# Intra-chunk attention of the GLA mixer: both scan directions merged into one masked tile, with a GpSimd pass over the diagonal

A Trainium2 kernel in raw Bass, reviewed for correctness before it was run.

## The reference

~~~python
import jax, jax.numpy as jnp
from jax import lax
import numpy as np
D_MODEL = 1024
BATCH = 1
SEQ = 128
DEPTH = 1
DEC_BATCH = 1
DEC_SEQ = 512
PAST_LEN = 128
GRID_W = 64
D_MIX = D_MODEL
GLA_HEADS = 4
GLA_WIDTH = D_MIX // 2
GLA_DV = GLA_WIDTH // GLA_HEADS
GLA_DK = GLA_DV // 2
GLA_LOWRANK = 16
GLA_GATE_NORM = 16.0
GLA_CHUNK = 64
SGU_WIDTH = D_MIX - GLA_WIDTH
SGU_GROUPS = 4
SGU_CH = SGU_WIDTH // SGU_GROUPS
SGU_CHUNK = 128
N_EXPERTS = 16
EC_CAPACITY_FACTOR = 2
D_EXPERT = 2048
EPS = 1e-6
QK_W = GLA_HEADS * GLA_DK
OFF_Q = 0
OFF_K = OFF_Q + QK_W
OFF_V = OFF_K + QK_W
OFF_G = OFF_V + GLA_WIDTH
OFF_AF = OFF_G + GLA_WIDTH
OFF_AB = OFF_AF + GLA_LOWRANK
OFF_U = OFF_AB + GLA_LOWRANK
OFF_SV = OFF_U + SGU_WIDTH
D_IN = OFF_SV + SGU_WIDTH
kernel_name = "hybrid_gla_sgu_ecmoe_diffusion_step"
def rmsnorm(x, w):
    xf = x.astype(jnp.float32)
    y = xf * lax.rsqrt(jnp.mean(xf * xf, axis=-1, keepdims=True) + EPS)
    return (y * w.astype(jnp.float32)).astype(x.dtype)
def grid_sincos(n_tokens, dtype):
    rows = n_tokens // GRID_W
    r = jnp.broadcast_to(jnp.arange(rows, dtype=jnp.float32)[:, None], (rows, GRID_W)).reshape(-1)
    col = jnp.broadcast_to(jnp.arange(GRID_W, dtype=jnp.float32)[None, :], (rows, GRID_W)).reshape(-1)
    nf = D_MODEL // 4
    omega = 1.0 / (10000.0 ** (jnp.arange(nf, dtype=jnp.float32) / nf))
    def emb(p):
        a = p[:, None] * omega[None, :]
        return jnp.concatenate([jnp.sin(a), jnp.cos(a)], axis=-1)
    return jnp.concatenate([emb(r), emb(col)], axis=-1).astype(dtype)
def gla_chunked(q, k, v, log_a, s0):
    b, T, H, DK = q.shape
    DV = v.shape[-1]
    n = T // GLA_CHUNK
    f32 = jnp.float32
    q = q.astype(f32).reshape(b, n, GLA_CHUNK, H, DK)
    k = k.astype(f32).reshape(b, n, GLA_CHUNK, H, DK)
    v32 = v.astype(f32).reshape(b, n, GLA_CHUNK, H, DV)
    cum = jnp.cumsum(log_a.astype(f32).reshape(b, n, GLA_CHUNK, H, DK), axis=2)
    qe = q * jnp.exp(cum)
    ke = k * jnp.exp(-cum)
    mask = jnp.tril(jnp.ones((GLA_CHUNK, GLA_CHUNK), dtype=bool))
    att = jnp.einsum('bnihd,bnjhd->bnhij', qe, ke)
    att = jnp.where(mask[None, None, None], att, 0.0)
    o_intra = jnp.einsum('bnhij,bnjhe->bnihe', att, v32)
    last = cum[:, :, -1]
    kd = k * jnp.exp(last[:, :, None] - cum)
    ds = jnp.einsum('bnjhd,bnjhe->bnhde', kd, v32)
    def step(S, inp):
        dec, d = inp
        return dec[..., None] * S + d, S
    s_fin, s_starts = lax.scan(step, s0.astype(f32),
                               (jnp.moveaxis(jnp.exp(last), 1, 0), jnp.moveaxis(ds, 1, 0)))
    o_inter = jnp.einsum('bnihd,nbhde->bnihe', qe, s_starts)
    out = (o_intra + o_inter).reshape(b, T, H, DV)
    return out.astype(v.dtype), s_fin.astype(v.dtype)
def sgu_chunked(u_in, v_in, norm_w, ws, bs):
    b, T, _ = u_in.shape
    u = jax.nn.gelu(u_in)
    v = rmsnorm(jax.nn.gelu(v_in).reshape(b, T, SGU_GROUPS, SGU_CH), norm_w.reshape(SGU_GROUPS, SGU_CH))
    v = v.reshape(b, T // SGU_CHUNK, SGU_CHUNK, SGU_GROUPS, SGU_CH)
    vm = jnp.einsum('gpq,bnqgc->bnpgc', ws, v) + bs.T[None, None, :, :, None]
    return u * vm.reshape(b, T, SGU_WIDTH)
def ec_moe(x, router_w, w1, w3, w2):
    b, T, D = x.shape
    N = b * T
    xf = x.reshape(N, D)
    probs = jax.nn.softmax(jnp.matmul(xf.astype(jnp.float32), router_w.astype(jnp.float32)), axis=-1)
    cap = EC_CAPACITY_FACTOR * N // N_EXPERTS
    gates, idx = lax.top_k(probs.T, cap)
    xe = xf[idx]
    h = jax.nn.silu(jnp.einsum('ecd,edf->ecf', xe, w1)) * jnp.einsum('ecd,edf->ecf', xe, w3)
    ye = jnp.einsum('ecf,efd->ecd', h, w2) * gates[..., None].astype(x.dtype)
    out = jnp.zeros_like(xf).at[idx.reshape(-1)].add(ye.reshape(-1, D))
    return out.reshape(b, T, D)
def trunk_layer(x, mod, s0_f, s0_b, norm1_w, w_in, wa2_f, ba_f, wa2_b, ba_b, gla_norm_w,
                sgu_norm_w, sgu_ws, sgu_bs, w_out, norm2_w, router_w, w1, w3, w2):
    b, T, _ = x.shape
    shift1, scale1, gate1, shift2, scale2, gate2 = jnp.split(mod[:, None, :].astype(x.dtype), 6, axis=-1)
    h = rmsnorm(x, norm1_w) * (1.0 + scale1) + shift1
    p = jnp.matmul(h, w_in)
    q = p[..., OFF_Q:OFF_Q + QK_W].reshape(b, T, GLA_HEADS, GLA_DK) * (GLA_DK ** -0.5)
    k = p[..., OFF_K:OFF_K + QK_W].reshape(b, T, GLA_HEADS, GLA_DK)
    v = p[..., OFF_V:OFF_V + GLA_WIDTH].reshape(b, T, GLA_HEADS, GLA_DV)
    g = p[..., OFF_G:OFF_G + GLA_WIDTH]
    la_f = jax.nn.log_sigmoid((jnp.matmul(p[..., OFF_AF:OFF_AF + GLA_LOWRANK], wa2_f) + ba_f).astype(jnp.float32)) / GLA_GATE_NORM
    la_b = jax.nn.log_sigmoid((jnp.matmul(p[..., OFF_AB:OFF_AB + GLA_LOWRANK], wa2_b) + ba_b).astype(jnp.float32)) / GLA_GATE_NORM
    la_f = la_f.reshape(b, T, GLA_HEADS, GLA_DK)
    la_b = la_b.reshape(b, T, GLA_HEADS, GLA_DK)
    o_f, s_f = gla_chunked(q, k, v, la_f, s0_f)
    o_b, s_b = gla_chunked(jnp.flip(q, 1), jnp.flip(k, 1), jnp.flip(v, 1), jnp.flip(la_b, 1), s0_b)
    o = rmsnorm(o_f + jnp.flip(o_b, 1), gla_norm_w).reshape(b, T, GLA_WIDTH) * jax.nn.silu(g)
    s = sgu_chunked(p[..., OFF_U:OFF_U + SGU_WIDTH], p[..., OFF_SV:OFF_SV + SGU_WIDTH], sgu_norm_w, sgu_ws, sgu_bs)
    x = x + gate1 * jnp.matmul(jnp.concatenate([o, s], axis=-1), w_out)
    h2 = rmsnorm(x, norm2_w) * (1.0 + scale2) + shift2
    x = x + gate2 * ec_moe(h2, router_w, w1, w3, w2)
    return x, s_f, s_b
def setup_inputs(seed: int = 0) -> dict:
    key = jax.random.key(seed)
    ks = jax.random.split(key, 32)
    f32 = jnp.float32
    nrm = lambda i, shape, s: jax.random.normal(ks[i], shape, f32) * s
    st_shape = (DEC_BATCH, DEPTH, GLA_HEADS, GLA_DK, GLA_DV)
    return {
        "x_prompt": nrm(0, (BATCH, SEQ, D_MODEL), 1.0),
        "x_sample": nrm(1, (DEC_BATCH, DEC_SEQ, D_MODEL), 1.0),
        "state_gla_fwd": nrm(2, st_shape, 0.5),
        "state_gla_bwd": nrm(3, st_shape, 0.5),
        "c": nrm(4, (DEC_BATCH, D_MODEL), 1.0),
        "c_ctx": nrm(5, (D_MODEL,), 1.0),
        "ada_w": nrm(6, (DEPTH, D_MODEL, 6 * D_MODEL), 0.5 * D_MODEL ** -0.5),
        "ada_b": nrm(7, (DEPTH, 6 * D_MODEL), 0.02),
        "norm1_w": 1.0 + nrm(8, (DEPTH, D_MODEL), 0.02),
        "w_in": nrm(9, (DEPTH, D_MODEL, D_IN), D_MODEL ** -0.5),
        "gla_wa2_f": nrm(10, (DEPTH, GLA_LOWRANK, QK_W), GLA_LOWRANK ** -0.5),
        "gla_ba_f": nrm(11, (DEPTH, QK_W), 0.1),
        "gla_wa2_b": nrm(12, (DEPTH, GLA_LOWRANK, QK_W), GLA_LOWRANK ** -0.5),
        "gla_ba_b": nrm(13, (DEPTH, QK_W), 0.1),
        "gla_norm_w": 1.0 + nrm(14, (DEPTH, GLA_DV), 0.02),
        "sgu_norm_w": 1.0 + nrm(15, (DEPTH, SGU_WIDTH), 0.02),
        "sgu_ws": nrm(16, (DEPTH, SGU_GROUPS, SGU_CHUNK, SGU_CHUNK), SGU_CHUNK ** -0.5),
        "sgu_bs": 1.0 + nrm(17, (DEPTH, SGU_GROUPS, SGU_CHUNK), 0.02),
        "w_out": nrm(18, (DEPTH, D_MIX, D_MODEL), D_MIX ** -0.5),
        "norm2_w": 1.0 + nrm(19, (DEPTH, D_MODEL), 0.02),
        "router_w": nrm(20, (DEPTH, D_MODEL, N_EXPERTS), D_MODEL ** -0.5),
        "exp_w1": nrm(21, (DEPTH, N_EXPERTS, D_MODEL, D_EXPERT), D_MODEL ** -0.5),
        "exp_w3": nrm(22, (DEPTH, N_EXPERTS, D_MODEL, D_EXPERT), D_MODEL ** -0.5),
        "exp_w2": nrm(23, (DEPTH, N_EXPERTS, D_EXPERT, D_MODEL), D_EXPERT ** -0.5),
        "final_norm_w": 1.0 + nrm(24, (D_MODEL,), 0.02),
    }
def reference(x_prompt, x_sample, state_gla_fwd, state_gla_bwd, c, c_ctx, ada_w, ada_b, norm1_w, w_in,
              gla_wa2_f, gla_ba_f, gla_wa2_b, gla_ba_b, gla_norm_w, sgu_norm_w, sgu_ws, sgu_bs, w_out,
              norm2_w, router_w, exp_w1, exp_w3, exp_w2, final_norm_w):
    def layer_params(l):
        return (norm1_w[l], w_in[l], gla_wa2_f[l], gla_ba_f[l], gla_wa2_b[l], gla_ba_b[l], gla_norm_w[l],
                sgu_norm_w[l], sgu_ws[l], sgu_bs[l], w_out[l], norm2_w[l], router_w[l],
                exp_w1[l], exp_w3[l], exp_w2[l])
    xp = x_prompt
    zero_state = jnp.zeros((xp.shape[0], GLA_HEADS, GLA_DK, GLA_DV), xp.dtype)
    ctx_f, ctx_b = [], []
    for l in range(DEPTH):
        mod_ctx = (jnp.matmul(jax.nn.silu(c_ctx), ada_w[l]) + ada_b[l])[None, :]
        xp, s_f, s_b = trunk_layer(xp, mod_ctx, zero_state, zero_state, *layer_params(l))
        ctx_f.append(s_f)
        ctx_b.append(s_b)
    y_prompt = rmsnorm(xp, final_norm_w)
    new_state_gla_fwd = jnp.stack(ctx_f, axis=1)
    new_state_gla_bwd = jnp.stack(ctx_b, axis=1)
    xs = x_sample + grid_sincos(x_sample.shape[1], x_sample.dtype)[None]
    for l in range(DEPTH):
        mod = jnp.matmul(jax.nn.silu(c), ada_w[l]) + ada_b[l]
        xs, _, _ = trunk_layer(xs, mod, state_gla_fwd[:, l], state_gla_bwd[:, l], *layer_params(l))
    y_sample = rmsnorm(xs, final_norm_w)
    return (y_prompt, y_sample, new_state_gla_fwd, new_state_gla_bwd)
_drawn_inputs = setup_inputs
def setup_inputs(seed=0):
    import zlib
    import numpy as np
    out = dict(_drawn_inputs(seed))
    spreads = {}
    factors = {'state_gla_fwd': 8.0,
     'state_gla_bwd': 8.0,
     'gla_norm_w': 8.0,
     'sgu_norm_w': 8.0,
     'sgu_bs': 8.0,
     'norm2_w': 8.0,
     'final_norm_w': 2.873}
    for name, (base, spread) in spreads.items():
        noise = np.random.default_rng([zlib.crc32(name.encode()), seed]).standard_normal(out[name].shape)
        drawn = base * np.exp(spread * noise) if base else spread * noise
        out[name] = __import__('jax').numpy.asarray(drawn.astype(out[name].dtype))
    for name, factor in factors.items():
        out[name] = (out[name] * factor).astype(out[name].dtype)
    return out
~~~

## The kernel before

This version passed the check below.

Parts that the change does not touch are left out, as marked.

~~~python
from contextlib import ExitStack
import numpy as np
import concourse.bass as bass
from concourse import mybir
ALU = mybir.AluOpType
ACT = mybir.ActivationFunctionType
F32 = mybir.dt.float32
I32 = mybir.dt.int32
U32 = mybir.dt.uint32
AX_X = mybir.AxisListType.X
P = 128
D = 1024
KT = D // P
SAMPLE, PROMPT = 512, 128
TILES = (SAMPLE + PROMPT) // P
ST = SAMPLE // P
TOK = SAMPLE + PROMPT
HEADS, DK, DV = 4, 64, 128
CH = 64
CHUNKS = TOK // CH
SCH = SAMPLE // CH
LOWRANK = 16
GATE_NORM = 16.0
GROUPS = 4
EXPERTS = 16
FE = 2048
CAP_S, CAP_P = 2 * SAMPLE // EXPERTS, 2 * PROMPT // EXPERTS
SLOTS = CAP_S + CAP_P
GRID_W = 64
EPS = 1e-6
LAST = EXPERTS - 1
COL_QK, COL_V, COL_G, COL_A, COL_U, COL_SV = 0, 512, 1024, 1536, 1568, 2080
BANKS = 8
ADA_ORDER = [0, 2, 1, 3] + list(range(4, 12))
CHUNK_F = 4096
RING = 6
TRUNK_RING = 3
V_ADAB, V_C, V_CCTX, V_N1, V_BS, V_BA, V_GLAW, V_ROWS = 0, 48, 56, 64, 72, 76, 80, 81
SHIFT1, SCALE1, GATE1, SHIFT2, SCALE2, GATE2 = 0, 8, 16, 24, 32, 40
def shape_constants():
    j = np.arange(P)[:, None]
    i = np.arange(P)[None, :]
    same = (j // CH) == (i // CH)
    ident = np.eye(P, dtype=np.float32)
    fwd = (same & (j <= i)).astype(np.float32)
    bwd = (same & (j >= i)).astype(np.float32)
    keep = np.broadcast_to((np.arange(TOK) % CH != 0).astype(np.float32), (P, TOK))
    table = np.concatenate([ident, fwd, bwd, keep], axis=1).astype(np.float32)
    nf = D // 4
    omega = (1.0 / (np.float32(10000.0) ** (np.arange(nf, dtype=np.float32) / np.float32(nf)))).astype(np.float32)
    def emb(n):
        a = np.arange(n, dtype=np.float32)[:, None] * omega[None, :]
        return np.concatenate([np.sin(a), np.cos(a)], axis=-1).astype(np.float32)
    return table, emb(SAMPLE // GRID_W), emb(GRID_W)
FIRST_KT, LATE_KT = (0, 1, 2, 3), (4, 5, 6, 7)
PLACED = {("out", ST, 0): 0, ("out", ST, 1): 1, ("pS",): 2, ("adaR", 11): 3, ("g2", 0): 4, ("g2", 2): 5, ("slotsS",): 7,
          ("adaT", 11): 6, ("g2", 1): 2, ("g2", 3): 3, ("XS", 0): 4, ("XS", 1): 7, ("hT", ST, 0): 5,
          ("hT", ST, 1): 6, ("logit", ST): 4, ("pP",): 7, ("slots",): 5, ("XP",): 6}
def job_numbers():
    names = [("posC",)] + [("posR", t) for t in range(ST)] + [("vec",)]
    names += [("adaR", 0)] + [("xT", k) for k in LATE_KT] + [("xTp", h) for h in range(2)]
    names += [("adaR", 2), ("adaT", 0)] + [("xT", k) for k in FIRST_KT] + [("adaT", 2)]
    names += [("qkS", m) for m in range(4)] + [("adaR", 1), ("adaT", 1), ("adaR", 3), ("adaT", 3)]
    names += [("qkP",), ("adaR", 4), ("wsT",)]
# ... lines 65 to 68 left out
    names += [("u", t) for t in range(TILES)]
    names += [(name, t) for t in range(2) for name in ("attF", "attB")] + [("g1", qd) for qd in range(4)]
    names += [("adaT", 6), ("adaR", 7)]
    names += [("sv", 0), ("sv", 1), ("mix", 0), ("o", 0)] + [(name, t - i) for t in range(2, TILES) for i, name in enumerate(("sv", "mix"))]
    names += [("adaT", 7), ("adaR", 8), ("adaR", 9), ("mix", ST)] + [("adaT", 8), ("adaT", 9), ("bias_two",), ("mT", 0, 0), ("mT", 0, 1), ("bias",)]
    for t in range(2, TILES + 1):
        if t < TILES:
            names += [("attF", t), ("attB", t)]
        names += [("o", t - 1), ("out", t - 2, 0)]
        names += [("adaR", 10)] * (t == 3) + [("adaT", 10)] * (t == 4)
# ... lines 79 to 88 left out
    for name in names:
        bank = PLACED.get(name)
        if bank is None:
            bank, turn = turn % BANKS, turn + 1
        numbers[name] = in_bank[bank] * BANKS + bank
        in_bank[bank] += 1
    return numbers, in_bank
JOB, TRUNK_IN_BANK = job_numbers()
ROLES = [["R1_0"], ["R3_0"], ["R1_1"], ["R3_1"], ["R1_2"], ["R3_2"], ["Y_A"], ["Y_B"]]
ROLE_BANK = {role: b for b, roles in enumerate(ROLES) for role in roles}
# ... lines 99 to 101 left out
OUT_ORDER = [ST] + list(range(ST))
PART = 32
PADDED = 3 * PART
PARTS = 3
EXPERT_CHUNKS = [(which, k2) for k2 in range(KT // 2) for which in range(2)]
ADA = [("ada", 512 * c) for c in range(12)]
EXTRA = ("first", "second")
TRUNK_CHUNKS = [(ADA[0], 0), (ADA[2], 1), (("in", COL_QK), 2), (ADA[1], "first"), (ADA[3], "second"), (ADA[4], 0), (("in", COL_V), 1),
                (ADA[5], 2), (("in", COL_G), 0), (ADA[6], 1), (("in", COL_U), 2), (ADA[7], 0), (("in", COL_SV), 1), (ADA[8], 2),
                (ADA[9], 0), (("out", 0), 1), (("out", 512), 2), (ADA[10], 0), (ADA[11], 0)]
CHUNK_OF = {c: n for n, (c, slot) in enumerate(TRUNK_CHUNKS)}
CHUNK_SLOT = [slot for c, slot in TRUNK_CHUNKS]
def loads_up_to(n):
    return CHUNK_SLOT[:n + 1].count(CHUNK_SLOT[n])
def chunk_before(slot, n):
    before = [i for i in range(n) if CHUNK_SLOT[i] == slot]
    return before[-1] if before else None
EXPERT_SLOT = [3, 4, 5, 0, 1, 2]
LOADS_BEFORE = [CHUNK_SLOT.count(s) for s in range(RING)]
EXPERT_LOADS = 12
def trunk_kernel(nc, x_prompt, x_sample, s0_f, s0_b, c, c_ctx, ada_w, ada_b, norm1_w, w_in, wa2_f, ba_f,
                 wa2_b, ba_b, gla_norm_w, sgu_norm_w, sgu_ws, sgu_bs, w_out, norm2_w, router_w, w1, w3, w2,
                 final_norm_w, table, pos_row, pos_col, y_prompt, y_sample, new_f, new_b):
    with ExitStack() as ctx:
        def sb(name, cols):
            return ctx.enter_context(nc.sbuf_tensor(name, [P, cols], F32))
        def sem(name):
            return ctx.enter_context(nc.semaphore(name))
        ring = sb("ring", RING * CHUNK_F)
        consts = sb("consts", 3 * P + TOK)
        ident = consts[:, 0:P]
        mask_f = consts[:, P:2 * P].bitcast(I32)
        mask_b = consts[:, 2 * P:3 * P].bitcast(I32)
        keep = consts[:, 3 * P:3 * P + TOK]
        vecs = sb("vecs", 96)
# ... lines 137 to 142 left out
        amp1 = sb("amp1", 2 * KT)[:].rearrange("p (k w) -> p k w", w=2)
        amp2 = sb("amp2", 2 * KT)[:].rearrange("p (k w) -> p k w", w=2)
        router = sb("router", KT * EXPERTS)[:].rearrange("p (k e) -> p k e", e=EXPERTS)
        bias_rows = sb("bias_rows", 2 * EXPERTS)[:].rearrange("p (w e) -> p w e", w=2)
        router_amp = sb("router_amp", 2 * KT * EXPERTS)[:].rearrange("p (w k e) -> p w k e", w=2, e=EXPERTS)
        x = sb("x", TILES * D)[:].rearrange("p (t d) -> p t d", t=TILES)
        feat = sb("feat", TILES * D)
        hT = feat[:].rearrange("p (k n) -> p k n", k=KT)
        xn2 = feat[:].rearrange("p (t d) -> p t d", t=TILES)
        probs = sb("probs", TILES * EXPERTS)[:].rearrange("p (t e) -> p t e", t=TILES)
        stats = sb("stats", 160)
        logits = sb("logits", TILES * EXPERTS)[:].rearrange("p (t e) -> p t e", t=TILES)
        chunk_decay = sb("chunk_decay", HEADS * CHUNKS)[:].rearrange("p (h n) -> p h n", h=HEADS)
        up = TRUNK_RING * CHUNK_F
        q = ring[:, up:up + 2560].rearrange("p (h n) -> p h n", h=HEADS)
        k = ring[:, up + 2560:up + 5120].rearrange("p (h n) -> p h n", h=HEADS)
        v = ring[:, up + 5120:up + 7680].rearrange("p (t n) -> p t n", t=TILES)
        g = ring[:, up + 7680:up + 10240].rearrange("p (t n) -> p t n", t=TILES)
        att = ring[:, up + 10240:up + 12288].rearrange("p (b d h n) -> p b d h n", b=2, d=2, h=HEADS)
        extra = {"first": ring[:, up + 4096:up + 8192], "second": ring[:, up + 8192:up + 12288]}
        pos_r = ring[0:SAMPLE // GRID_W, up:up + 512]
        pos_c = ring[0:GRID_W, up + 512:up + 1024]
        both = sb("both", 15872)
        z = both[:, 0:2560]
        cum = both[:, 2560:5120]
        rem = both[:, 5120:7680]
        states = both[:, 0:5120].rearrange("p (n h e) -> p n h e", n=CHUNKS, h=HEADS)
        xn = both[:, 0:5120].rearrange("p (t d) -> p t d", t=TILES)
        gate1_rows = both[:, 5120:7168].rearrange("p (w d) -> p w d", w=2)
        kd = both[:, 7680:10240].rearrange("p (t h d) -> p t h d", t=TILES, h=HEADS)
        a_up = both[:, 7680:8192].rearrange("p (h n) -> p h n", h=HEADS)
        aT = both[:, 8192:8832]
        w_a = both[:, 8832:9088].rearrange("p (k n) -> p k n", k=KT)
        vec_rows = both[:, 9088:9216]
        ws = both[:, 9216:9728].rearrange("p (g n) -> p g n", g=GROUPS)
        o_tok = both[:, 7680:8704].rearrange("p (b n) -> p b n", b=2)
        o_sq = both[:, 8704:9216]
# ... lines 180 to 224 left out
        psum = ctx.enter_context(nc.psum_tensor("psum", [P, BANKS, 512], F32))
        xn2_dram = nc.dram_tensor("xn2_dram", [TOK, D], F32, kind="Internal").ap()
        acc_dram = nc.dram_tensor("acc_dram", [TOK, D], F32, kind="Internal").ap()
# ... lines 228 to 251 left out
        xq_turned = sem("xq_turned")
        xe_ready = sem("xe_ready")
        vecs2_loaded = sem("vecs2_loaded")
        sel_ready = sem("sel_ready")
        slots_ready = sem("slots_ready")
        ident_loaded = sem("ident_loaded")
        consts_loaded = sem("consts_loaded")
        vecs_loaded = sem("vecs_loaded")
        ws_loaded = sem("ws_loaded")
        x_loaded = [sem(f"x_loaded{t}") for t in range(TILES)]
        pos_loaded = sem("pos_loaded")
        wa_zeroed = sem("wa_zeroed")
        wa_loaded = sem("wa_loaded")
        router_loaded = sem("router_loaded")
        sguw_loaded = sem("sguw_loaded")
        s0_loaded = sem("s0_loaded")
        final_loaded = sem("final_loaded")
        pool_zeroed = sem("pool_zeroed")
        vec_step = sem("vec_step")
        act_step = sem("act_step")
        vec_expert_step = sem("vec_expert_step")
        vec_final_step = sem("vec_final_step")
        silu_c_ready = sem("silu_c_ready")
        x_pos_ready = sem("x_pos_ready")
        x_squared = sem("x_squared")
        x_recip = sem("x_recip")
        x_rs = sem("x_rs")
        xn_ready = sem("xn_ready")
        mod_ready = sem("mod_ready")
        hs_act = sem("hs_act")
        hs_dve = sem("hs_dve")
        hp_act = sem("hp_act")
        hp_dve = sem("hp_dve")
        z_ln = sem("z_ln")
        cum_ready = sem("cum_ready")
        rem_ready = sem("rem_ready")
        exp_cum = sem("exp_cum")
# ... lines 289 to 344 left out
        def chunk(slot):
            return ring[:, slot * CHUNK_F:(slot + 1) * CHUNK_F]
        def wait_trunk_chunk(pe, n):
            slot = CHUNK_SLOT[n]
# ... lines 349 to 357 left out
        def wait_trunk_chunk_read(sp, n):
            name, col = TRUNK_CHUNKS[n][0]
            if name == "ada":
                wait_filled(sp, JOB["adaR", col // 512])
            elif name == "in":
                last = {COL_QK: ("qkP",), COL_V: ("v", TILES - 1), COL_G: ("g", TILES - 1),
                        COL_U: ("u", TILES - 1), COL_SV: ("sv", TILES - 1)}[col]
# ... lines 365 to 367 left out
        def wait_expert_chunk_read(sp, m, expert):
            back, m = (1, m + EXPERT_LOADS) if m < 0 else (0, m)
            when = expert - back
            if m < 6:
                sp.wait_ge(w13_read, m + 1 + when * 6)
            elif m < 8:
                wait_role_filled(sp, ("R1_2", "R3_2")[m - 6], when)
            elif m < 11:
                sp.wait_ge(w2_read, m - 7 + when * 3)
            else:
# ... lines 378 to 389 left out
        def _(sp):
# ... lines 391 to 397 left out
            for n, ((name, col), slot) in enumerate(TRUNK_CHUNKS):
# ... lines 399 to 401 left out
                if n == 5:
                    sp.dma_start(qk_slot[:, 4:8, :], qk_second).then_inc(slot_loaded[2], 16)
                if slot not in EXTRA and chunk_before(slot, n) is not None:
                    wait_trunk_chunk_read(sp, chunk_before(slot, n))
                src = {"ada": ada_k, "in": in_k, "out": out_k}[name][:, :, col:col + 512]
# ... lines 407 to 460 left out
            sp.wait_ge(last_saved, 32)
        @block.gpsimd
        def _(pool):
            nc.gpsimd.memset(silu_c, 0.0).then_inc(silu_c_zeroed, 1)
            nc.gpsimd.memset(a_up, 0.0).then_inc(wa_zeroed, 1)
            pool.wait_ge(wa_zeroed, 1)
            pool.wait_ge(mod_ready, 2)
            for gr in range(4):
                lo = gr * PART
                pool.dma_start(a_up[lo:lo + LOWRANK, :, 0:DK], wa2_f[0].rearrange("r (h n) -> r h n", n=DK)).then_inc(wa_loaded, 16)
                pool.dma_start(a_up[lo + LOWRANK:lo + 2 * LOWRANK, :, DK:P], wa2_b[0].rearrange("r (h n) -> r h n", n=DK))\
                    .then_inc(wa_loaded, 16)
            pool.dma_start(w_a, in_k[:, :, COL_A:COL_A + 2 * LOWRANK]).then_inc(wa_loaded, 16)
            pool.dma_start(router, router_w[0].rearrange("(p k) e -> p k e", k=KT)).then_inc(router_loaded, 16)
            for i, src in enumerate((norm2_w[0], ada_b[0, 128 * SHIFT2:128 * SHIFT2 + D], ada_b[0, 128 * SCALE2:128 * SCALE2 + D])):
                pool.dma_start(vecs2[:, i, :], src.rearrange("(p k) -> p k", k=KT)).then_inc(vecs2_loaded, 16)
            pool.dma_start(sgu_w, sgu_norm_w.to_broadcast([P, 512])).then_inc(sguw_loaded, 16)
            wait_filled(pool, JOB["adaR", 3])
            nc.gpsimd.memset(att, 0.0).then_inc(pool_zeroed, 1)
            def save_rows(t):
                pool.wait_ge(x1_ready, t + 1)
                pool.dma_start(acc_dram[t * P:(t + 1) * P, :], x[:, t, :]).then_inc(acc_saved, 16)
                pool.wait_ge(xn2_ready, t + 1)
                pool.dma_start(xn2_dram[t * P:(t + 1) * P, :], xn2[:, t, :]).then_inc(xn2_saved, 16)
            def gather(expert):
                for part in range(PARTS):
                    pool.indirect_dma_start(out=xq[:, part, :], out_offset=None, in_=xn2_dram.rearrange("t (a n) -> (t a) n", a=4),
                                            in_offset=bass.IndirectOffsetOnAxis(ap=slot_quarter[:, part, expert:expert + 1], axis=0))\
                        .then_inc(gathered, 16)
            for t in range(ST):
                save_rows(t)
            wait_filled(pool, JOB["slotsS",])
            nc.gpsimd.memset(xe[:, :, SLOTS:PADDED], 0.0).then_inc(xe_zeroed, 1)
            pool.wait_ge(xn2_saved, 16 * ST)
            pool.wait_ge(slots_ready, 1)
            pool.indirect_dma_start(out=xe_rows[0:CAP_S, :], out_offset=None, in_=xn2_dram[0:SAMPLE, :],
                                    in_offset=bass.IndirectOffsetOnAxis(ap=slot_first_s[0:CAP_S, 0:1], axis=0)).then_inc(gathered, 16)
            save_rows(ST)
            pool.dma_start(final_w, final_norm_w.rearrange("(a n) -> a n", a=1).to_broadcast([P, D])).then_inc(final_loaded, 16)
            pool.wait_ge(xn2_saved, 16 * TILES)
            pool.wait_ge(slots_ready, 2)
            pool.indirect_dma_start(out=xe_rows_p, out_offset=None, in_=xn2_dram,
                                    in_offset=bass.IndirectOffsetOnAxis(ap=slot_first_p[0:CAP_P, 0:1], axis=0)).then_inc(gathered_p, 16)
            gather(1)
            for expert in range(LAST):
                if expert + 2 < EXPERTS:
                    pool.wait_ge(xq_turned, expert + 1)
                    gather(expert + 2)
                wait_role_stored(pool, "Y_A", expert)
                pool.wait_ge(acc_saved, 16 * (TILES + expert))
                pool.indirect_dma_start(out=acc_dram, out_offset=bass.IndirectOffsetOnAxis(ap=slot_tok[0:SLOTS, expert:expert + 1], axis=0),
                                        in_=y[0:SLOTS, :], in_offset=None, compute_op=ALU.add).then_inc(acc_saved, 16)
            pool.wait_ge(acc_saved, 16 * (TILES + LAST))
            pool.indirect_dma_start(out=last_rows, out_offset=None, in_=acc_dram,
                                    in_offset=bass.IndirectOffsetOnAxis(ap=slot_tok[0:SLOTS, LAST:EXPERTS], axis=0))\
                .then_inc(last_loaded, 16)
            pool.wait_ge(y_saved, 16 * TILES)
            pool.wait_ge(last_scaled, 1)
            pool.indirect_dma_start(out=y_sample.rearrange("b n d -> (b n) d"),
                                    out_offset=bass.IndirectOffsetOnAxis(ap=slot_tok[0:CAP_S, LAST:EXPERTS], axis=0),
                                    in_=last_out[0:CAP_S, :], in_offset=None).then_inc(last_saved, 16)
            pool.wait_ge(last_moved, 1)
            pool.indirect_dma_start(out=y_prompt.rearrange("b n d -> (b n) d"),
                                    out_offset=bass.IndirectOffsetOnAxis(ap=slot_out_p[0:CAP_P, LAST:EXPERTS], axis=0),
                                    in_=last_out_p, in_offset=None).then_inc(last_saved, 16)
        @block.tensor
        def _(pe):
# ... lines 528 to 537 left out
            def ada_turn(c5):
# ... lines 539 to 541 left out
                for j in range(4):
                    mm = nc.tensor.transpose(bank(n)[:, j * P:(j + 1) * P], ada_rows_of(c5)[:, j * P:(j + 1) * P], ident)
                filled(mm, n)
            def ada_turn_by_row(c5):
# ... lines 546 to 551 left out
                for k8 in range(KT):
                    mm = nc.tensor.matmul(bank(n)[at:at + P // 2, 2 * k8:2 * k8 + 2], rows[:, k8, :], sel, start=True, stop=True)
                filled(mm, n)
            def project(name, col, tiles=range(TILES)):
                w = wait_trunk_chunk(pe, CHUNK_OF["in", col])
                for t in tiles:
# ... lines 558 to 562 left out
                    filled(mm, n)
            pe.wait_ge(ident_loaded, 16)
            pe.wait_ge(pos_loaded, 32)
            n = JOB["posC",]
            for half in range(2):
                mm = nc.tensor.matmul(bank(n)[GRID_W * half:GRID_W * (half + 1), :], ident[0:GRID_W, 0:GRID_W], pos_c, start=True, stop=True)
            filled(mm, n)
            for t in range(ST):
                n = JOB["posR", t]
                for half in range(2):
                    row = ident[0:SAMPLE // GRID_W, 2 * t + half:2 * t + half + 1].to_broadcast([SAMPLE // GRID_W, GRID_W])
                    mm = nc.tensor.matmul(bank(n)[GRID_W * half:GRID_W * (half + 1), :], row, pos_r, start=True, stop=True)
                filled(mm, n)
            pe.wait_ge(vecs_loaded, 16 * 8)
            n = JOB["vec",]
            filled(nc.tensor.transpose(bank(n)[:, 0:V_ROWS], vec_rows[0:V_ROWS, :], ident[0:V_ROWS, 0:V_ROWS]), n)
            pe.wait_ge(silu_c_ready, 1)
            ada_product(0)
            def turn_x(kt):
                n = JOB["xT", kt]
                wait_bank_free(pe, n)
                for t in range(ST):
                    mm = nc.tensor.transpose(bank(n)[:, t * P:(t + 1) * P], xn[:, t, kt * P:(kt + 1) * P], ident)
                filled(mm, n)
            pe.wait_ge(xn_ready, TILES)
            for kt in LATE_KT:
                turn_x(kt)
            for half in range(2):
                n = JOB["xTp", half]
                wait_bank_free(pe, n)
                for j in range(4):
                    kt = 4 * half + j
                    mm = nc.tensor.transpose(bank(n)[:, j * P:(j + 1) * P], xn[:, ST, kt * P:(kt + 1) * P], ident)
                filled(mm, n)
            ada_product(2)
# ... lines 598 to 644 left out
            for gr in range(GROUPS):
                mm = nc.tensor.transpose(bank(n)[:, gr * P:(gr + 1) * P], ws[:, gr, :], ident)
            filled(mm, n)
            pe.wait_ge(wa_loaded, 16 * 9)
# ... lines 649 to 659 left out
            for hd in range(HEADS):
                n = JOB["zS", hd]
                wait_bank_free(pe, n)
                filled(nc.tensor.matmul(bank(n), a_up[:, hd, :], aT[:, 0:SAMPLE], start=True, stop=True), n)
            n = JOB["zP",]
            wait_bank_free(pe, n)
            for hd in range(HEADS):
                mm = nc.tensor.matmul(bank(n)[:, hd * P:(hd + 1) * P], a_up[:, hd, :], aT[:, SAMPLE:TOK], start=True, stop=True)
            filled(mm, n)
            project("v", COL_V)
# ... lines 670 to 676 left out
            for t in range(TILES):
                n = JOB["kd", t]
                wait_bank_free(pe, n)
                for hd in range(HEADS):
                    mm = nc.tensor.transpose(bank(n)[:, hd * P:(hd + 1) * P], kdT[:, hd, t * P:(t + 1) * P], ident)
                filled(mm, n)
            for t in range(TILES):
# ... lines 684 to 688 left out
                for hd in range(HEADS):
                    for half, n in enumerate(jobs):
                        rows = slice(half * CH, (half + 1) * CH)
                        mm = nc.tensor.matmul(bank(n)[:, hd * P:(hd + 1) * P], kd[rows, t, hd, :],
                                              v[rows, t, hd * P:(hd + 1) * P], start=True, stop=True)
                        if hd == HEADS - 1:
                            filled(mm, n)
            def gate_rows(name, gate, quarters):
                for qd in quarters:
                    n = JOB[name, qd]
                    wait_bank_free(pe, n)
                    for j in range(4):
                        mm = nc.tensor.matmul(bank(n)[:, j * P:(j + 1) * P],
                                              mod[:, gate + 4 * (qd % 2) + j, qd // 2:qd // 2 + 1].to_broadcast([P, P]), ident,
                                              start=True, stop=True)
                    filled(mm, n)
            def attention(t):
                jobs = (JOB["attF", t], JOB["attB", t])
                for n in jobs:
                    wait_bank_free(pe, n)
                for hd in range(HEADS):
                    for d, n in enumerate(jobs):
                        mm = nc.tensor.matmul(bank(n)[:, hd * P:(hd + 1) * P], k[d * DK:(d + 1) * DK, hd, t * P:(t + 1) * P],
                                              q[d * DK:(d + 1) * DK, hd, t * P:(t + 1) * P], start=True, stop=True)
                        if hd == HEADS - 1:
                            filled(mm, n)
            def gla_out(t):
                n = JOB["o", t]
                wait_bank_free(pe, n)
                wait_stored(pe, JOB["attF", t])
                wait_stored(pe, JOB["attB", t])
                for hd in range(HEADS):
                    o = bank(n)[:, hd * P:(hd + 1) * P]
                    vh = v[:, t, hd * P:(hd + 1) * P]
                    nc.tensor.matmul(o, att[:, t % 2, 0, hd, :], vh, start=(hd == 0), stop=False, skip_group_check=True)
                    nc.tensor.matmul(o, att[:, t % 2, 1, hd, :], vh, start=False, stop=False, skip_group_check=True)
                for hd in range(HEADS):
                    o = bank(n)[:, hd * P:(hd + 1) * P]
                    for half in range(2):
                        ck = 2 * t + half
                        mm = nc.tensor.matmul(o[half * CH:(half + 1) * CH, :], q[:, hd, ck * CH:(ck + 1) * CH],
                                              states[:, ck, hd, :], start=False, stop=True, skip_group_check=True)
                filled(mm, n)
            def mix_channels(t):
                n = JOB["mix", t]
                pe.wait_ge(sgu_vn_ready, t + 1)
                wait_bank_free(pe, n)
                for gr in range(GROUPS):
                    mm = nc.tensor.matmul(bank(n)[:, gr * P:(gr + 1) * P], wsT[:, gr, :],
                                          s_vn(t)[:, gr * P:(gr + 1) * P], start=True, stop=True)
                filled(mm, n)
            project("u", COL_U)
            pe.wait_ge(qe_ready, 1)
            pe.wait_ge(ke_ready, 1)
# ... lines 743 to 762 left out
            def mix_turn(t):
                pe.wait_ge(o_ready, t + 1)
                pe.wait_ge(s_ready, t + 1)
                for half in range(2):
# ... lines 767 to 769 left out
                    for j in range(4):
                        mm = nc.tensor.transpose(bank(n)[:, j * P:(j + 1) * P], src[:, j * P:(j + 1) * P], ident)
                    filled(mm, n)
            def mix_out(t, half):
# ... lines 774 to 783 left out
            def route_turn(t):
                pe.wait_ge(x1_ready, t + 1)
                for half in range(2):
                    n = JOB["hT", t, half]
                    wait_bank_free(pe, n)
                    for j in range(4):
                        kt = 4 * half + j
                        mm = nc.tensor.transpose(bank(n)[:, j * P:(j + 1) * P], by_row(x[:, t, :])[:, kt, :], ident)
                    filled(mm, n)
            def route(t):
# ... lines 794 to 808 left out
            def route_bias():
# ... lines 810 to 812 left out
                for w in range(2):
                    mm = nc.tensor.matmul(bank(n)[:, w * EXPERTS:(w + 1) * EXPERTS], ident[0:2, w:w + 1].to_broadcast([2, P]), bias_two,
                                          start=True, stop=True)
                filled(mm, n)
            pe.wait_ge(mod_summed, 8)
# ... lines 818 to 883 left out
            def prompt_rows():
# ... lines 885 to 891 left out
                wait_stored(pe, n)
            def expert_products(expert, first=False, last=False):
                def up(which, part, kt, w):
                    role = f"{('R1', 'R3')[which]}_{part}"
                    if kt == 0:
# ... lines 897 to 970 left out
        def _(act):
            steps = [0]
            def link(ins):
                steps[0] += 1
                ins.then_inc(act_step, 1)
                act.wait_ge(act_step, steps[0])
            act.dma_start(ident, table[:, 0:P]).then_inc(ident_loaded, 16)
            for row, src in vec_sources:
                act.dma_start(vec_rows[row:row + src.shape[0], 0:src.shape[1]], src).then_inc(vecs_loaded, 16)
# ... lines 980 to 1206 left out
        def _(dve):
# ... lines 1208 to 1234 left out
            for t in (0, 1, 2, ST):
                nc.vector.tensor_scalar(xn[:, t, :], x[:, t, :], stats[:, 10 + t:11 + t], None, ALU.mult).then_inc(xn_ready, 1)
            def store_mod_by_row(first, end):
                dve.wait_ge(vecs2_loaded, 48)
# ... lines 1239 to 1247 left out
                dve.wait_ge(mod_summed, end)
            def store_mod(first, end, wait=True):
                for c5 in range(first, end):
                    n = JOB["adaT", c5]
# ... lines 1252 to 1255 left out
                    wait_stored(dve, n)
                    nc.vector.tensor_tensor(dst, dst, vecs[:, V_ADAB + 4 * c5:V_ADAB + 4 * c5 + 4, None].to_broadcast([P, 4, 2]),
                                            ALU.add).then_inc(mod_summed, 1)
                if wait:
# ... lines 1260 to 1267 left out
            for first, four in ((0, FIRST_KT), (4, LATE_KT)):
                store_mod(first // 4, first // 4 + 1, wait=False)
                store_mod(first // 4 + 2, first // 4 + 3, wait=False)
                dve.wait_ge(mod_summed, 2 * (first // 4 + 1))
                ks = slice(first, first + 4)
                nc.vector.scalar_tensor_tensor(amp1[:, ks, :], mod[:, SCALE1 + first:SCALE1 + first + 4, :], 1.0,
                                               vecs[:, V_N1 + first:V_N1 + first + 4, None].to_broadcast([P, 4, 2]), ALU.add, ALU.mult)\
                    .then_inc(mod_ready, 1)
                dve.wait_ge(mod_ready, first // 4 + 1)
# ... lines 1277 to 1299 left out
            for hd in range(HEADS):
                n = JOB["zS", hd]
                wait_filled(dve, n)
                stored(nc.vector.tensor_scalar(z3[:, hd, 0:SAMPLE], bank(n), vecs[:, V_BA + hd:V_BA + hd + 1], None, ALU.add), n)
            n = JOB["zP",]
            wait_filled(dve, n)
            for hd in range(HEADS):
                ins = nc.vector.tensor_scalar(z3[:, hd, SAMPLE:TOK], bank(n)[:, hd * P:(hd + 1) * P],
                                              vecs[:, V_BA + hd:V_BA + hd + 1], None, ALU.add)
            stored(ins, n)
            dve.wait_ge(consts_loaded, 16)
# ... lines 1311 to 1319 left out
            link(nc.vector.tensor_copy(total, cum4[:, :, CH - 1]))
            tot_b = stats[:, 40:80, None].to_broadcast([P, HEADS * CHUNKS, CH])
            link(nc.vector.tensor_tensor(cum4[DK:P], tot_b[DK:P], cum4[DK:P], ALU.subtract))
            nc.vector.tensor_tensor(cum4[DK:P], cum4[DK:P], z4[DK:P], ALU.add).then_inc(cum_ready, 1)
# ... lines 1324 to 1334 left out
            nc.vector.tensor_tensor(k2, k2, cum, ALU.mult).then_inc(ke_ready, 1)
            dve.wait_ge(ident_loaded, 16)
            nc.vector.tensor_reduce(sel, ident.rearrange("p (q c) -> p c q", q=4)[:, 0:2, :], AX_X, ALU.add).then_inc(sel_ready, 1)
            store_mod(4, 6)
            dve.wait_ge(qe_ready, 1)
            dve.wait_ge(ke_ready, 1)
            link(nc.vector.memset(states[0:DK, SCH, :, :], 0.0))
            link(nc.vector.memset(states[DK:P, SCH + 1, :, :], 0.0))
            dve.wait_ge(s0_loaded, 32)
            dve.wait_ge(decay_ready, 1)
            for ck in range(CHUNKS):
                wait_stored(dve, JOB["ds", ck])
            def advance(rows, dst, src, ck):
                for hd in range(HEADS):
                    ins = nc.vector.scalar_tensor_tensor(dst[rows, hd, :], src[rows, hd, :], chunk_decay[rows, hd, ck:ck + 1],
                                                         dst[rows, hd, :], ALU.mult, ALU.add)
                return ins
            lower, upper = slice(0, DK), slice(DK, P)
            for i in range(SCH - 1):
                advance(lower, states[:, i + 1], states[:, i], i)
                link(advance(upper, states[:, SCH - 2 - i], states[:, SCH - 1 - i], SCH - 1 - i))
            advance(lower, fin, states[:, SCH + 1], SCH + 1)
            advance(upper, fin, states[:, SCH], SCH).then_inc(fin_ready, 1)
            def mask(t):
                for d, name, m in ((0, "attF", mask_f), (1, "attB", mask_b)):
                    n = JOB[name, t]
                    wait_filled(dve, n)
                    if t >= 2:
                        wait_filled(dve, JOB["o", t - 2])
                    stored(nc.vector.copy_predicated(att[:, t % 2, d, :, :], m[:, None, :].to_broadcast([P, HEADS, P]),
                                                     bank(n).rearrange("p (h n) -> p h n", h=HEADS)), n)
            def head_norm(t):
                ot, squares = o_rows(t), keep[:, 0:512] if t == 0 else o_sq
                wait_stored(dve, JOB["o", t])
                link(nc.vector.tensor_tensor(squares, ot, ot, ALU.mult))
                link(nc.vector.tensor_reduce(stats[:, 104:108], squares.rearrange("p (g n) -> p g n", g=HEADS), AX_X, ALU.add))
                mean_recip(stats[:, 104:108], stats[:, 104:108], DV, o_recip)
                dve.wait_ge(o_rs, t + 1)
                o3 = ot.rearrange("p (g n) -> p g n", g=HEADS)
                link(nc.vector.tensor_tensor(o3, o3, stats[:, 108:112, None].to_broadcast([P, HEADS, P]), ALU.mult))
                nc.vector.tensor_tensor(ot, ot, g[:, t, :], ALU.mult).then_inc(o_ready, 1)
            dve.wait_ge(pool_zeroed, 1)
            mask(0)
            mask(1)
            store_mod_by_row(6, 7)
            def mix_store(t):
                n = JOB["mix", t]
                wait_filled(dve, n)
# ... lines 1383 to 1391 left out
            for t in range(TILES):
# ... lines 1393 to 1398 left out
                sv3 = sv.rearrange("p (g n) -> p g n", g=GROUPS)
                nc.vector.tensor_tensor(sv3, sv3, stats[:, 84:88, None].to_broadcast([P, GROUPS, P]), ALU.mult)\
                    .then_inc(sgu_vn_ready, 1)
                if t >= 1:
# ... lines 1403 to 1408 left out
            def second_amps():
                link(nc.vector.scalar_tensor_tensor(amp2, mod[:, SCALE2:SCALE2 + KT, :], 1.0,
                                                    vecs2[:, 0, :, None].to_broadcast([P, KT, 2]), ALU.add, ALU.mult))
                dve.wait_ge(router_loaded, 16)
                for w in range(2):
                    ins = nc.vector.tensor_tensor(router_amp[:, w], router, amp2[:, :, w:w + 1].to_broadcast([P, KT, EXPERTS]), ALU.mult)
                ins.then_inc(router_amp_ready, 1)
            def residual(t, half):
# ... lines 1417 to 1466 left out
            def softmax(lo, hi):
# ... lines 1468 to 1470 left out
                link(nc.vector.tensor_reduce(top, part, AX_X, ALU.max))
                nc.vector.tensor_tensor(part, part, top[:, :, None].to_broadcast([P, n, EXPERTS]), ALU.subtract).then_inc(max_ready, 1)
                dve.wait_ge(exp_ready, 1 if lo == 0 else 2)
                total = stats[:, 120 + lo:120 + hi]
                link(nc.vector.tensor_reduce(total, part, AX_X, ALU.add))
                link(nc.vector.reciprocal(total, total))
                nc.vector.tensor_tensor(probs[:, lo:hi, 0:EXPERTS], part, total[:, :, None].to_broadcast([P, n, EXPERTS]), ALU.mult)\
                    .then_inc(probs_ready, 1)
            def top_start(name, work):
# ... lines 1480 to 1596 left out
            def expert_work(expert, last=False):
                expert_steps = [0]
                PER_EXPERT = 2
# ... lines 1600 to 1663 left out
_INS = ["x_prompt", "x_sample", "state_gla_fwd", "state_gla_bwd", "c", "c_ctx", "ada_w", "ada_b", "norm1_w", "w_in",
        "gla_wa2_f", "gla_ba_f", "gla_wa2_b", "gla_ba_b", "gla_norm_w", "sgu_norm_w", "sgu_ws", "sgu_bs", "w_out",
        "norm2_w", "router_w", "exp_w1", "exp_w3", "exp_w2", "final_norm_w"]
_OUTS = [(1, PROMPT, D), (1, SAMPLE, D), (1, 1, HEADS, DK, DV), (1, 1, HEADS, DK, DV)]
def kernel(**inputs):
# ... lines 1669 to 1676 left out
    for name, a in named:
        arrays[f"in_{name}_dram"] = a
        args.append(nc.dram_tensor(f"in_{name}_dram", a.shape, _mybir.dt.from_np(a.dtype), kind="ExternalInput").ap())
    for i, shape in enumerate(_OUTS):
        args.append(nc.dram_tensor(f"out_{i}_dram", shape, F32, kind="ExternalOutput").ap())
# ... lines 1682 to 1685 left out
~~~

## The change

Forward and backward scores of a token tile used to sit in two masked buffers, each multiplied with `v` on the tensor engine. On the diagonal the decay factors cancel, so both directions hold the same value there, and elsewhere in a chunk exactly one direction applies. The change writes both into one buffer (forward for j <= i, backward for j > i) and has GpSimd multiply it by ones-plus-identity to count the diagonal twice. This removes four of the eight intra-chunk matmuls per tile and halves the `att` buffer.

~~~diff
--- before.py
+++ after.py
@@ -42,9 +42,9 @@
     i = np.arange(P)[None, :]
     same = (j // CH) == (i // CH)
     ident = np.eye(P, dtype=np.float32)
     fwd = (same & (j <= i)).astype(np.float32)
-    bwd = (same & (j >= i)).astype(np.float32)
+    bwd = (same & (j > i)).astype(np.float32)
     keep = np.broadcast_to((np.arange(TOK) % CH != 0).astype(np.float32), (P, TOK))
     table = np.concatenate([ident, fwd, bwd, keep], axis=1).astype(np.float32)
     nf = D // 4
     omega = (1.0 / (np.float32(10000.0) ** (np.arange(nf, dtype=np.float32) / np.float32(nf)))).astype(np.float32)
@@ -157,9 +157,10 @@
         q = ring[:, up:up + 2560].rearrange("p (h n) -> p h n", h=HEADS)
         k = ring[:, up + 2560:up + 5120].rearrange("p (h n) -> p h n", h=HEADS)
         v = ring[:, up + 5120:up + 7680].rearrange("p (t n) -> p t n", t=TILES)
         g = ring[:, up + 7680:up + 10240].rearrange("p (t n) -> p t n", t=TILES)
-        att = ring[:, up + 10240:up + 12288].rearrange("p (b d h n) -> p b d h n", b=2, d=2, h=HEADS)
+        att = ring[:, up + 10240:up + 11264].rearrange("p (b h n) -> p b h n", b=2, h=HEADS)
+        twice_diag = ring[:, up + 11264:up + 11392]
         extra = {"first": ring[:, up + 4096:up + 8192], "second": ring[:, up + 8192:up + 12288]}
         pos_r = ring[0:SAMPLE // GRID_W, up:up + 512]
         pos_c = ring[0:GRID_W, up + 512:up + 1024]
         both = sb("both", 15872)
@@ -266,8 +267,10 @@
         sguw_loaded = sem("sguw_loaded")
         s0_loaded = sem("s0_loaded")
         final_loaded = sem("final_loaded")
         pool_zeroed = sem("pool_zeroed")
+        twice_diag_ready = sem("twice_diag_ready")
+        att_ready = sem("att_ready")
         vec_step = sem("vec_step")
         act_step = sem("act_step")
         vec_expert_step = sem("vec_expert_step")
         vec_final_step = sem("vec_final_step")
@@ -476,8 +479,16 @@
                 pool.dma_start(vecs2[:, i, :], src.rearrange("(p k) -> p k", k=KT)).then_inc(vecs2_loaded, 16)
             pool.dma_start(sgu_w, sgu_norm_w.to_broadcast([P, 512])).then_inc(sguw_loaded, 16)
             wait_filled(pool, JOB["adaR", 3])
             nc.gpsimd.memset(att, 0.0).then_inc(pool_zeroed, 1)
+            pool.wait_ge(ident_loaded, 16)
+            nc.gpsimd.tensor_scalar(twice_diag, ident, 1.0, None, ALU.add).then_inc(twice_diag_ready, 1)
+            pool.wait_ge(twice_diag_ready, 1)
+            def double_diagonal(t):
+                wait_stored(pool, JOB["attF", t])
+                wait_stored(pool, JOB["attB", t])
+                nc.gpsimd.tensor_tensor(att[:, t % 2, :, :], att[:, t % 2, :, :], twice_diag[:, None, :].to_broadcast([P, HEADS, P]), ALU.mult)\
+                    .then_inc(att_ready, 1)
             def save_rows(t):
                 pool.wait_ge(x1_ready, t + 1)
                 pool.dma_start(acc_dram[t * P:(t + 1) * P, :], x[:, t, :]).then_inc(acc_saved, 16)
                 pool.wait_ge(xn2_ready, t + 1)
@@ -486,10 +497,14 @@
                 for part in range(PARTS):
                     pool.indirect_dma_start(out=xq[:, part, :], out_offset=None, in_=xn2_dram.rearrange("t (a n) -> (t a) n", a=4),
                                             in_offset=bass.IndirectOffsetOnAxis(ap=slot_quarter[:, part, expert:expert + 1], axis=0))\
                         .then_inc(gathered, 16)
+            for t in range(3):
+                double_diagonal(t)
             for t in range(ST):
                 save_rows(t)
+                if t + 3 < TILES:
+                    double_diagonal(t + 3)
             wait_filled(pool, JOB["slotsS",])
             nc.gpsimd.memset(xe[:, :, SLOTS:PADDED], 0.0).then_inc(xe_zeroed, 1)
             pool.wait_ge(xn2_saved, 16 * ST)
             pool.wait_ge(slots_ready, 1)
@@ -714,15 +729,13 @@
                             filled(mm, n)
             def gla_out(t):
                 n = JOB["o", t]
                 wait_bank_free(pe, n)
-                wait_stored(pe, JOB["attF", t])
-                wait_stored(pe, JOB["attB", t])
+                pe.wait_ge(att_ready, t + 1)
                 for hd in range(HEADS):
                     o = bank(n)[:, hd * P:(hd + 1) * P]
                     vh = v[:, t, hd * P:(hd + 1) * P]
-                    nc.tensor.matmul(o, att[:, t % 2, 0, hd, :], vh, start=(hd == 0), stop=False, skip_group_check=True)
-                    nc.tensor.matmul(o, att[:, t % 2, 1, hd, :], vh, start=False, stop=False, skip_group_check=True)
+                    nc.tensor.matmul(o, att[:, t % 2, hd, :], vh, start=(hd == 0), stop=False, skip_group_check=True)
                 for hd in range(HEADS):
                     o = bank(n)[:, hd * P:(hd + 1) * P]
                     for half in range(2):
                         ck = 2 * t + half
@@ -1355,14 +1368,16 @@
                 link(advance(upper, states[:, SCH - 2 - i], states[:, SCH - 1 - i], SCH - 1 - i))
             advance(lower, fin, states[:, SCH + 1], SCH + 1)
             advance(upper, fin, states[:, SCH], SCH).then_inc(fin_ready, 1)
             def mask(t):
-                for d, name, m in ((0, "attF", mask_f), (1, "attB", mask_b)):
+                for name, m in (("attF", mask_f), ("attB", mask_b)):
                     n = JOB[name, t]
                     wait_filled(dve, n)
-                    if t >= 2:
+                    if name == "attB":
+                        wait_stored(dve, JOB["attF", t])
+                    elif t >= 2:
                         wait_filled(dve, JOB["o", t - 2])
-                    stored(nc.vector.copy_predicated(att[:, t % 2, d, :, :], m[:, None, :].to_broadcast([P, HEADS, P]),
+                    stored(nc.vector.copy_predicated(att[:, t % 2, :, :], m[:, None, :].to_broadcast([P, HEADS, P]),
                                                      bank(n).rearrange("p (h n) -> p h n", h=HEADS)), n)
             def head_norm(t):
                 ot, squares = o_rows(t), keep[:, 0:512] if t == 0 else o_sq
                 wait_stored(dve, JOB["o", t])
~~~

## The check

The check is the build for the chip, then a run in the instruction-level simulator with its race detector on. The run must end, and the outputs must be finite and agree with the reference within bounds. The ways it can end:

A. it passes
B. a data race: two accesses to the same memory (SBUF, PSUM or DRAM) that nothing orders, a PSUM bank conflict among them
C. a semaphore race: a wait that different increments can meet, or an increment or clear that is not ordered with a wait and can change what the wait sees
D. deadlock or hang: instructions wait on each other for ever, whether the build finds the cycle, the simulator stops, or the run times out
E. NaN or inf turns up in an output or on the way
F. wrong values: finite, but they differ from the reference by more than the check allows
G. a read of memory that was never written or still holds another tile's data, or an access out of bounds
H. the build refuses the kernel: no space, an operand or instruction that the hardware rules do not allow, or a check of the builder such as low-precision accumulation
I. the chip stops the program with an error

## The review, before the run

**Algebra.** `att` is laid out [j, head, i]. The forward mask keeps j <= i. The new backward mask `same & (j > i)` is its strict complement inside a chunk, so each in-chunk cell is written by exactly one direction. On the diagonal, exp(cum)·exp(-cum) cancels forward. The backward half adds `z4` back, so its suffix sum is inclusive and cancels too. Both diagonals are q_i·k_i up to rounding, and doubling one replaces the sum. `ident + 1.0` is 2 on the diagonal and 1 elsewhere.

**Reuse of `att`.** The forward copy for tile t+2 rewrites the diagonal, so doubling does not accumulate. Cells outside the chunk stay at the memset zero, times 1.

**Layout.** `att` is 2·4·128 = 1024 columns, up+10240 to up+11264. `twice_diag` takes the next 128. Both lie inside the old 2048-column `att`, within ring slot 5. The earlier tenant, chunk "second" (ADA[3]), is finished at `wait_filled(pool, JOB["adaR", 3])`, which precedes the memset and the `twice_diag` write in Pool order.

**Later tenant of slot 5.** An expert chunk replaces this region. Slot 5 also holds most of `g`, last read in `head_norm(4)`, so a correct load must already follow o(4). That job now follows `att_ready` 5, hence Pool's last read of `twice_diag`. The load's own wait is not shown.

**DVE against DVE.** Both directions now write the same tile. `wait_stored(dve, JOB["attF", t])` orders the backward copy after the forward one.

**DVE against Pool and PE.** Pool waits for both stores of tile t. PE waits for `att_ready` >= t+1. For t >= 2 the forward copy waits for o(t-2), which itself waited for Pool's pass t-2. The backward copy inherits this by program order. Write-after-read on both buffers is closed.

**Pool against Pool.** `twice_diag_ready` orders the table before its use. The memset reaches the first multiply through `pool_zeroed`, the DVE copies and their stored counts.

**Counts.** `att_ready` has one producer and five increments: tiles 0, 1, 2 first, then 3 after `save_rows(0)` and 4 after `save_rows(1)`. Waits are 1 to 5. `ident_loaded` is one DMA worth 16, waited at 16.

**PSUM group.** Only the hd == 0 matmul starts, clearing the bits of the whole bank. The other heads overwrite clear columns, and the inter-chunk matmuls accumulate. Removing the second matmul per head does not disturb this.

**Operands.** The GpSimd operations are SBUF-only and fp32. The broadcast has the same form as the mask's. Two more semaphores are needed, and nothing shown suggests that they run out.

**Least trusted: Pool's program order.** o(3) now needs `double_diagonal(3)`, which sits behind `save_rows(0)` and so behind `x1_ready` >= 1 and `xn2_ready` >= 1. Likewise o(4) needs tile 1's x1 and xn2. In the job list, iteration t emits the masks of t, then o(t-1), then out(t-2, 0).

Tile 0's out therefore starts in iteration 2, while o(3) comes in iteration 4. Tile 1's starts in iteration 3, while o(4) comes in iteration 5. The lag is two iterations. A cycle appears only if DVE or ACT defers xn2 of tile t beyond its first wait on o(t+3). The xn2 code is hidden, but the per-tile waits in `save_rows` and the chosen offset of 3 suggest xn2 is produced progressively. Tiles 0 to 2 are doubled before any save, so o(0) to o(2) carry no such dependence.

**Numerics.** Differences are at fp32 rounding on the diagonal. A top-k flip is conceivable but unlikely.

**Other uses of the backward mask.** A hidden reader of `mask_b` that needs the diagonal would break. The visible cumulative sums and routing do not use it.

Chances: A 0.81, B 0.04, C 0.02, D 0.07, E 0.005, F 0.025, G 0.005, H 0.02, I 0.005.

Forecast: A.

## The result

The version passed the check. It also gave the right result on a Trainium2 chip.

## An earlier try

An earlier version of this change failed with a data race:

~~~text
RaceCondition: Single-core race (core 0)
WRITE(ring) without proper synchronization with prior op WRITE(ring) which is DVE instruction #135, but this WRITE is only synchronized with DVE instructions through #126.
Prior Instruction I-3363 : DVE CopyPredicated wait:S[psum_filled0]>=10 out=[dt.float32@ring_set+22528:[[24576, 128], [1, 512]]] in=[dt.int32@consts_set+128:[[1024, 128], [0, 4], [1, 128]], dt.float32@psum_set:[[4096, 128], [1, 512]]]  update:S[psum_stored0]++1
Current Instruction I-3365 : DVE CopyPredicated wait:S[psum_filled1]>=10 out=[dt.float32@ring_set+22528:[[24576, 128], [1, 512]]] in=[dt.int32@consts_set+256:[[1024, 128], [0, 4], [1, 128]], dt.float32@psum_set+512:[[4096, 128], [1, 512]]]  update:S[psum_stored1]++1
~~~

From that version to this one:

~~~diff
--- before.py
+++ after.py
@@ -1366,19 +1366,21 @@
             for i in range(SCH - 1):
                 advance(lower, states[:, i + 1], states[:, i], i)
                 link(advance(upper, states[:, SCH - 2 - i], states[:, SCH - 1 - i], SCH - 1 - i))
             advance(lower, fin, states[:, SCH + 1], SCH + 1)
             advance(upper, fin, states[:, SCH], SCH).then_inc(fin_ready, 1)
             def mask(t):
                 for name, m in (("attF", mask_f), ("attB", mask_b)):
                     n = JOB[name, t]
                     wait_filled(dve, n)
-                    if t >= 2:
+                    if name == "attB":
+                        wait_stored(dve, JOB["attF", t])
+                    elif t >= 2:
                         wait_filled(dve, JOB["o", t - 2])
                     stored(nc.vector.copy_predicated(att[:, t % 2, :, :], m[:, None, :].to_broadcast([P, HEADS, P]),
                                                      bank(n).rearrange("p (h n) -> p h n", h=HEADS)), n)
             def head_norm(t):
                 ot, squares = o_rows(t), keep[:, 0:512] if t == 0 else o_sq
                 wait_stored(dve, JOB["o", t])
                 link(nc.vector.tensor_tensor(squares, ot, ot, ALU.mult))
                 link(nc.vector.tensor_reduce(stats[:, 104:108], squares.rearrange("p (g n) -> p g n", g=HEADS), AX_X, ALU.add))
                 mean_recip(stats[:, 104:108], stats[:, 104:108], DV, o_recip)
~~~

## Which parts matter

Each of these was run through the same check:

- the change without its part at lines 718 to 719 (from `wait_stored(pe, JOB["attF", t])`) of the kernel before: failed with a data race ("RaceCondition: Single-core race (core 0) / READ(ring) without proper synchronization with prior op WRITE(ring) which is Pool instruction #24, but this READ is only synchronized with Pool instructions through #21. / Prior Instruction I-269 :  PL TensorTensor wait:S[psum_stored1]>=10 out=[dt.float32@ring_set+22528:[[24576, 128], [1, 512]]] in=[dt.float32@ring_set+22528:[[24576, 128], [1, 512]], dt.float32@ring_set+23552:[[24576, 128], [0, 4], [1, 128]]] op=AluOpType.mult  update:S[att_ready]++1")
- the change without its part at lines 723 to 1364 (from `nc.tensor.matmul(o, att[:, t % 2, 0, hd, :], vh, start=(hd == 0), stop`) of the kernel before: was refused by the build ("IndexError: too many indices for AP: access pattern is 4-dimensional, but 5 were indexed /   line 1696, in kernel: trunk_kernel(nc, *args) /   line 541, in trunk_kernel: @block.tensor")

## Why

Before the change, the two scan directions had separate buffers. Nothing had to order one direction's copy against the other, and the tensor engine could read as soon as both were stored. Merging them, with a GpSimd pass in between, calls for new orderings and puts more weight on an old one, the reuse wait.

**Forward copy before backward copy.** Both `copy_predicated` calls now name `att[:, t % 2, :, :]`. The line that orders them is `wait_stored(dve, JOB["attF", t])`, taken when `name == "attB"`. The earlier try lacked it, and the detector reported a write against a write. Both instructions had `out=[dt.float32@ring_set+22528:[[24576, 128], [1, 512]]]`, and the second was "only synchronized with DVE instructions through #126" while the first was #135. Sharing the in-order Vector queue was not enough for the detector. The masks choose different cells, `j <= i` against `j > i`, but the report names the whole 512-column range. Whether that race could have damaged data on a chip is not shown.

**GpSimd pass before the matmuls.** `gla_out` now waits with `pe.wait_ge(att_ready, t + 1)`. The stored counts prove only that DVE has finished. The run that kept the old two waits failed: the read of `ring` was not synchronised with the Pool TensorTensor that updates `att_ready`. The new wait also covers the DVE stores, because `double_diagonal` waits for both before it multiplies.

**Reuse two tiles later.** The forward copy for t >= 2 waits for `JOB["o", t - 2]`. That job's matmuls waited for `att_ready` of t - 2, so both Pool's pass and PE's read are finished. The backward copy follows the forward one. Dropping this wait could expose the buffer to the copy for tile t, unless an earlier wait in the lines left out covers it; not run.

**Pool's program order.** Pool runs tiles 0 to 2 first, tile 3 after `save_rows(0)` and tile 4 after `save_rows(1)`: five increments for waits 1 to 5. The job list places `("out", t - 2, 0)` right after `("o", t - 1)`, so tile 0's output starts two iterations before o(3), and tile 1's two before o(4).

A plausible slip is to run tiles 3 and 4 after the whole `save_rows` loop. In the job list o(3) stands before out(2), and out(2) before out(3). If PE follows that order, it would wait at o(3) for Pool's fourth increment. Pool would stand earlier in its own code, in `save_rows(2)`, waiting for an `x1_ready` that comes only after o(3). That is not run, and the PE lines that place the calls are left out.

**Values.** The diagonal holds q·k in both directions, since the decay cancels, so it must count twice. `ident + 1.0` gives two on the diagonal and one elsewhere. The strict mask lets each in-chunk cell be written once, and the forward copy rewrites the diagonal before each doubling. Keeping `j >= i` would only rewrite the diagonal with a nearly equal value. Leaving out the doubling would lose one of the two diagonal terms. Neither was run.

**PSUM.** Only `start=(hd == 0)` starts the bank. As the Trainium skill's PSUM page describes, that clears the written bits of the whole bank on the quadrants written. The other heads therefore overwrite, and the inter-chunk matmuls then add. One matmul fewer per head leaves this intact.

**Shape.** Restoring the old matmul and mask lines, which give `att` five indices, was refused with an IndexError in the tensor block, so the new four-dimensional tile and the merged matmul belong together.

The evidence does not isolate the ring's slot reuse, the `twice_diag_ready` wait or the `pool_zeroed` link. They are covered only by the overall pass.

## On a chip

The version also gave the right result on a Trainium2 chip. Nothing shown reports its speed. The Trainium skill's GPSIMD page says that consecutive Pool instructions do not order different Q7 cores; by the code, the new Pool operations are elementwise on the same partitions, and the multiplies come after a wait on `twice_diag_ready`.

## The review in hindsight

The forecast was right. The deciding steps were "DVE against DVE" and "DVE against Pool and PE". The first saw that both directions now write one tile and named `wait_stored(dve, JOB["attF", t])` as the order, which is exactly the edge the earlier try lacked. The second named `att_ready` as the order for PE, and the run with the old waits confirms that it is needed.

The two-iteration lag worked out for Pool's queue was also sound, and the pass closes it. Least trust and the largest failing chance (D, 0.07) went to Pool's order, where lines are hidden. The races shown came from versions that lacked one of the two edges, which the review rightly treated as closed in this one. The review did not say what would happen without either edge, so it did not show how much rested on them.

## What to carry to other kernels

When two buffers are merged into one, look for writers that needed no order before, including two instructions on the same engine: the detector refused two Vector copies into one tile with no wait between them, even though their masks choose different cells. When a new engine's pass is put between a producer and a consumer, make the consumer wait for the new pass, because the old producer's count no longer proves that the data is final. Before dropping the old wait, check that the pass itself waits for the producer and that nothing else rested on that wait; check also that the buffer's next writer is ordered after the pass.
